# Moving normalisation statistics and short-lived vector-engine intermediates from SBUF into idle PSUM banks

A Trainium2 kernel in raw Bass, reviewed for correctness before it was run.

## The reference

~~~python
import math
import jax, jax.numpy as jnp
from jax import lax
import numpy as np
D_MODEL = 1024
BATCH = 1
SEQ = 512
DEPTH = 2
DEC_BATCH = 1
DEC_SEQ = 32
PAST_LEN = 256
CHUNK = 64
N_A_LAYERS = DEPTH // 2
N_B_LAYERS = DEPTH - N_A_LAYERS
CONV_CH = D_MODEL
CONV_WIDTH = 31
N_HEADS = 16
QK_NOPE = 64
QK_ROPE = 32
V_HEAD = 64
KV_LORA = 256
Q_LORA = 512
ROPE_THETA = 10000.0
QBLOCK = 128
NORM_EPS = 1e-6
ATTN_SCALE = 1.0 / math.sqrt(QK_NOPE + QK_ROPE)
kernel_name = 'yoco_conformer_conv_mla_stream_step'
def rmsnorm(x, g):
    xf = x.astype(jnp.float32)
    y = xf * lax.rsqrt(jnp.mean(xf * xf, axis=-1, keepdims=True) + NORM_EPS)
    return (y * g.astype(jnp.float32)).astype(x.dtype)
def layernorm(x, g, b):
    xf = x.astype(jnp.float32)
    mu = jnp.mean(xf, axis=-1, keepdims=True)
    xc = xf - mu
    y = xc * lax.rsqrt(jnp.mean(xc * xc, axis=-1, keepdims=True) + NORM_EPS)
    return (y * g.astype(jnp.float32) + b.astype(jnp.float32)).astype(x.dtype)
def rope(x, pos):
    half = x.shape[-1] // 2
    inv = ROPE_THETA ** (-jnp.arange(half, dtype=jnp.float32) / half)
    ang = pos.astype(jnp.float32)[:, None] * inv[None, :]
    shape = (1, pos.shape[0]) + (1,) * (x.ndim - 3) + (half,)
    cos = jnp.cos(ang).reshape(shape)
    sin = jnp.sin(ang).reshape(shape)
    xf = x.astype(jnp.float32)
    x1, x2 = xf[..., :half], xf[..., half:]
    return jnp.concatenate([x1 * cos - x2 * sin, x2 * cos + x1 * sin], axis=-1).astype(x.dtype)
def conv_module(u, buf, w_in, w_dw, b_dw, g_ln, b_ln, w_out):
    a, gl, z = jnp.split(u @ w_in, 3, axis=-1)
    v = a * jax.nn.sigmoid(gl)
    vp = jnp.concatenate([buf.astype(v.dtype), v], axis=1)
    y = lax.conv_general_dilated(vp, w_dw[:, None, :].astype(vp.dtype), window_strides=(1,),
                                 padding='VALID', dimension_numbers=('NWC', 'WIO', 'NWC'),
                                 feature_group_count=CONV_CH) + b_dw
    y = jax.nn.silu(layernorm(y, g_ln, b_ln))
    out = (y * jax.nn.silu(z)) @ w_out
    return out, vp[:, vp.shape[1] - (CONV_WIDTH - 1):]
def mla_kv_side(h, pos, g_kv_in, w_kv_a, g_kv_a):
    lat = rmsnorm(h, g_kv_in) @ w_kv_a
    c = rmsnorm(lat[..., :KV_LORA], g_kv_a)
    kr = rope(lat[..., KV_LORA:], pos)
    return c, kr
def latent_attention(q_nope, q_rope, q_pos, c, kr, k_pos, w_uk, w_uv):
    q_lat = jnp.einsum('bthn,chn->bthc', q_nope, w_uk)
    s = (jnp.einsum('bthc,bsc->bhts', q_lat, c).astype(jnp.float32)
         + jnp.einsum('bthr,bsr->bhts', q_rope, kr).astype(jnp.float32)) * ATTN_SCALE
    allowed = (k_pos[None, :] // CHUNK) <= (q_pos[:, None] // CHUNK)
    s = jnp.where(allowed[None, None], s, -jnp.inf)
    p = jax.nn.softmax(s, axis=-1).astype(c.dtype)
    o_lat = jnp.einsum('bhts,bsc->bthc', p, c)
    return jnp.einsum('bthc,chv->bthv', o_lat, w_uv)
def mla_mixer(u, pos, c, kr, k_pos, blocked, w_b_in, g_q_a, w_q_b, w_kv_b, w_b_out):
    B, T, _ = u.shape
    p = u @ w_b_in
    qa, z = p[..., :Q_LORA], p[..., Q_LORA:]
    q = (rmsnorm(qa, g_q_a) @ w_q_b).reshape(B, T, N_HEADS, QK_NOPE + QK_ROPE)
    q_nope = q[..., :QK_NOPE]
    q_rope = rope(q[..., QK_NOPE:], pos)
    w_kvb = w_kv_b.reshape(KV_LORA, N_HEADS, QK_NOPE + V_HEAD)
    w_uk, w_uv = w_kvb[..., :QK_NOPE], w_kvb[..., QK_NOPE:]
    if blocked:
        nb = T // QBLOCK
        split = lambda a: a.reshape((B, nb, QBLOCK) + a.shape[2:]).swapaxes(0, 1)
        def blk(args):
            qn, qr, qp = args
            return latent_attention(qn, qr, qp, c, kr, k_pos, w_uk, w_uv)
        o = lax.map(blk, (split(q_nope), split(q_rope), pos.reshape(nb, QBLOCK)))
        o = o.swapaxes(0, 1).reshape(B, T, N_HEADS, V_HEAD)
    else:
        o = latent_attention(q_nope, q_rope, pos, c, kr, k_pos, w_uk, w_uv)
    o = o.reshape(B, T, N_HEADS * V_HEAD)
    return (o * jax.nn.silu(z)) @ w_b_out
def trunk(x, pos, conv_bufs, past_c, past_kr, blocked,
          g_pre, g_post, w_a_in, w_a_dw, b_a_dw, g_a_ln, b_a_ln, w_a_out,
          g_kv_in, w_kv_a, g_kv_a, w_kv_b, w_b_in, g_q_a, w_q_b, w_b_out):
    h = x
    new_conv = []
    c_new = kr_new = None
    c_all = kr_all = k_pos = None
    for layer in range(DEPTH):
        u = rmsnorm(h, g_pre[layer])
        if layer < N_A_LAYERS:
            i = layer
            out, buf = conv_module(u, conv_bufs[i], w_a_in[i], w_a_dw[i], b_a_dw[i],
                                   g_a_ln[i], b_a_ln[i], w_a_out[i])
            new_conv.append(buf)
        else:
            if layer == N_A_LAYERS:
                c_new, kr_new = mla_kv_side(h, pos, g_kv_in, w_kv_a, g_kv_a)
                if past_c is None:
                    c_all, kr_all, k_pos = c_new, kr_new, pos
                else:
                    c_all = jnp.concatenate([past_c.astype(c_new.dtype), c_new], axis=1)
                    kr_all = jnp.concatenate([past_kr.astype(kr_new.dtype), kr_new], axis=1)
                    k_pos = jnp.arange(past_c.shape[1] + x.shape[1])
            j = layer - N_A_LAYERS
            out = mla_mixer(u, pos, c_all, kr_all, k_pos, blocked,
                            w_b_in[j], g_q_a[j], w_q_b[j], w_kv_b, w_b_out[j])
        h = h + rmsnorm(out, g_post[layer])
    return h, jnp.stack(new_conv, axis=0), c_new, kr_new
def setup_inputs(seed: int = 0) -> dict:
    key = jax.random.key(seed)
    ks = jax.random.split(key, 24)
    f32 = jnp.float32
    nrm = lambda k, shape, fan: jax.random.normal(k, shape, f32) * (fan ** -0.5)
    gain = lambda k, shape: 1.0 + 0.05 * jax.random.normal(k, shape, f32)
    small = lambda k, shape: 0.02 * jax.random.normal(k, shape, f32)
    return {
        'x_prompt': jax.random.normal(ks[0], (BATCH, SEQ, D_MODEL), f32),
        'x_sample': jax.random.normal(ks[1], (DEC_BATCH, DEC_SEQ, D_MODEL), f32),
        'state_conv': jax.random.normal(ks[2], (N_A_LAYERS, DEC_BATCH, CONV_WIDTH - 1, CONV_CH), f32),
        'cache_kv_latent': jax.random.normal(ks[3], (DEC_BATCH, PAST_LEN, KV_LORA), f32),
        'cache_k_rope': jax.random.normal(ks[4], (DEC_BATCH, PAST_LEN, QK_ROPE), f32),
        'g_pre': gain(ks[5], (DEPTH, D_MODEL)),
        'g_post': gain(ks[6], (DEPTH, D_MODEL)),
        'w_a_in': nrm(ks[7], (N_A_LAYERS, D_MODEL, 3 * CONV_CH), D_MODEL),
        'w_a_dw': nrm(ks[8], (N_A_LAYERS, CONV_WIDTH, CONV_CH), CONV_WIDTH),
        'b_a_dw': small(ks[9], (N_A_LAYERS, CONV_CH)),
        'g_a_ln': gain(ks[10], (N_A_LAYERS, CONV_CH)),
        'b_a_ln': small(ks[11], (N_A_LAYERS, CONV_CH)),
        'w_a_out': nrm(ks[12], (N_A_LAYERS, CONV_CH, D_MODEL), CONV_CH),
        'g_kv_in': gain(ks[13], (D_MODEL,)),
        'w_kv_a': nrm(ks[14], (D_MODEL, KV_LORA + QK_ROPE), D_MODEL),
        'g_kv_a': gain(ks[15], (KV_LORA,)),
        'w_kv_b': nrm(ks[16], (KV_LORA, N_HEADS * (QK_NOPE + V_HEAD)), KV_LORA),
        'w_b_in': nrm(ks[17], (N_B_LAYERS, D_MODEL, Q_LORA + N_HEADS * V_HEAD), D_MODEL),
        'g_q_a': gain(ks[18], (N_B_LAYERS, Q_LORA)),
        'w_q_b': nrm(ks[19], (N_B_LAYERS, Q_LORA, N_HEADS * (QK_NOPE + QK_ROPE)), Q_LORA),
        'w_b_out': nrm(ks[20], (N_B_LAYERS, N_HEADS * V_HEAD, D_MODEL), N_HEADS * V_HEAD),
    }
def reference(x_prompt, x_sample, state_conv, cache_kv_latent, cache_k_rope,
              g_pre, g_post, w_a_in, w_a_dw, b_a_dw, g_a_ln, b_a_ln, w_a_out,
              g_kv_in, w_kv_a, g_kv_a, w_kv_b, w_b_in, g_q_a, w_q_b, w_b_out):
    weights = (g_pre, g_post, w_a_in, w_a_dw, b_a_dw, g_a_ln, b_a_ln, w_a_out,
               g_kv_in, w_kv_a, g_kv_a, w_kv_b, w_b_in, g_q_a, w_q_b, w_b_out)
    pos_p = jnp.arange(x_prompt.shape[1])
    zero_bufs = jnp.zeros((N_A_LAYERS, x_prompt.shape[0], CONV_WIDTH - 1, CONV_CH), x_prompt.dtype)
    y_prompt, conv_state_prompt, kv_latent_prompt, k_rope_prompt = trunk(
        x_prompt, pos_p, zero_bufs, None, None, True, *weights)
    past_len = cache_kv_latent.shape[1]
    pos_s = past_len + jnp.arange(x_sample.shape[1])
    y_sample, conv_state_sample, kv_latent_sample, k_rope_sample = trunk(
        x_sample, pos_s, state_conv, cache_kv_latent, cache_k_rope, False, *weights)
    return (y_prompt, y_sample, conv_state_prompt, kv_latent_prompt, k_rope_prompt,
            conv_state_sample, kv_latent_sample, k_rope_sample)
_drawn_inputs = setup_inputs
def setup_inputs(seed=0):
    import zlib
    import numpy as np
    out = dict(_drawn_inputs(seed))
    spreads = {}
    factors = {}
    for name, (base, spread) in spreads.items():
        noise = np.random.default_rng([zlib.crc32(name.encode()), seed]).standard_normal(out[name].shape)
        drawn = base * np.exp(spread * noise) if base else spread * noise
        out[name] = __import__('jax').numpy.asarray(drawn.astype(out[name].dtype))
    for name, factor in factors.items():
        out[name] = (out[name] * factor).astype(out[name].dtype)
    return out
~~~

## The kernel before

This version passed the check below.

Parts that the change does not touch are left out, as marked.

~~~python
from contextlib import ExitStack
import concourse.bass as bass
from concourse import mybir
F32 = mybir.dt.float32
F32R = mybir.dt.float32r
BF16 = mybir.dt.bfloat16
ALU = mybir.AluOpType
ACT = mybir.ActivationFunctionType
AX_X = mybir.AxisListType.X
P = 128
D = 1024
KD = D // P
SEQ, DEC, PAST = 512, 32, 256
T = SEQ + DEC
HB = T // 2
NB = 2
LORA = 256
KL = LORA // P
QL = 512
KQ = QL // P
HEADS, NOPE, ROPE, VH = 16, 64, 32, 64
GH = 4
NG = HEADS // GH
KEYS = T + PAST
SKEYS = KEYS - SEQ
WIDTH = 31
HIST = WIDTH - 1
VCOLS = HIST + SEQ + HIST + DEC
CCOLS = VCOLS - HIST
CHUNK = 64
EPS = 1e-6
SCALE = 1.0 / float(NOPE + ROPE) ** 0.5
NEG = -1e30
STAGES = 5
RING = 16
POOL_TAPS = 7
PADDS = POOL_TAPS - 1
LAST_DVE_TAPS, PE_TAPS = 13, 10
def tap_split(j):
    return (LAST_DVE_TAPS, LAST_DVE_TAPS + PE_TAPS) if j == KD - 1 else (WIDTH - POOL_TAPS, WIDTH - POOL_TAPS)
PRODS = 4
U_IN = 0
U_AO = U_IN + 8 * KD
U_KV = U_AO + 2 * KD
U_Q = U_KV + KD
U_Z = U_Q + KD
U_G = U_Z + 2 * KD
GU = KQ + KL
U_BO = U_G + NG * GU
UNITS = U_BO + 2 * KD
POOL_FINAL = 5
AO_AFTER = (1, 2, 3, 4, 5, 6, 7, 8)
TASKS3 = ([("kv", m, 0) for m in range(3)] + [("q", m, 0) for m in range(KQ)]
          + [("kv", m, 1) for m in range(3)] + [("q", m, 1) for m in range(KQ)]
          + [("z", m, b) for m in range(KD) for b in range(2)])
ZTASK = TASKS3.index(("z", 0, 0))
C_AT, Q_AT = 4, 6
N_IN, N_LN, N_O, N_H, N_KV, N_Q, N_F = 0, 2, (4, 6), (5, 7), 8, 9, 10
def group_task(kind, m, half=0):
    eng = {"rope": "dve", "nope": "act", "k": ("act", "dve")[half], "v": ("dve", "act")[m % 2]}[kind]
    return kind, m, half, eng
GTASKS = [group_task(*t) for t in (
    ("rope", 2, 0), ("rope", 2, 1), ("nope", 0, 0), ("k", 0, 0), ("v", 0), ("nope", 0, 1), ("v", 1), ("nope", 1, 0),
    ("nope", 1, 1), ("v", 2), ("k", 0, 1), ("v", 3), ("k", 1, 0), ("v", 4), ("k", 1, 1), ("v", 5), ("v", 6))]
NTASK = len(GTASKS)
QTASKS = max(i for i, t in enumerate(GTASKS) if t[0] in ("rope", "nope")) + 1
KT = 7
NS = 9
NITEM = NG * NS
PROLOGUE = 12
STEPS = NITEM + 2
STEP_TASKS = []
for i in range(STEPS):
    n = PROLOGUE + sum(map(len, STEP_TASKS))
    STEP_TASKS.append([t for t in range(n, n + (1 if i % 4 == 3 else 2)) if t < NG * NTASK])
ACT_PT = NITEM - 5
AHEAD = {0: (10,), 1: (11,), 6: (12,), 7: (13,), 9: (14,), 10: (15,), 11: (16, 17), 15: (18,), 16: (19,), 19: (20,), 20: (21,), 21: (22, 23),
         24: (24,), 25: (25,), 28: (26,), 29: (27,), 30: (28,), 31: (29,), 33: (30,), 34: (31,)}
FTASKS = [(m, b) for c in range(2) for b in range(2) for m in range(4 * c, 4 * c + 4)]
# ... lines 80 to 93 left out
V_DW = 32
V_BDW = V_DW + 8 * WIDTH
V_GLN, V_BLN, V_KVIN = V_BDW + 8, V_BDW + 16, V_BDW + 24
V_KVA = V_KVIN + 8
V_QA = V_KVA + 2
NVEC = V_QA + 4
# ... lines 100 to 113 left out
def build(nc, x_t, state_t, ckv_t, ckr_t, w_in, w_ao, w_kv, w_bi, w_qb, w_kb, w_bo, vecs_d, cc_d, ss_d, krs_d,
          y_out, conv_out, c_out, kr_out):
    ctx = ExitStack()
    with ctx:
        def sem(name):
            return ctx.enter_context(nc.semaphore(name))
        def keep(name, shape, dt=F32, side="left"):
            return ctx.enter_context(nc.sbuf_tensor(name, shape, dt, side=side))
        def region(side, *specs):
            st = ExitStack()
            return st, [st.enter_context(nc.sbuf_tensor(n, s, d, side=side)) for n, s, d in specs]
# ... lines 125 to 177 left out
        ps = ctx.enter_context(nc.psum_tensor("ps", [P, 8, 512], F32))
# ... lines 179 to 263 left out
        def scale_unit(dve, u):
            raw = stage[:, u % STAGES, 0:unit_cols(u)]
            gain = unit_gain(u)
            dve.wait_ge(stage_in[u % STAGES], 16 * (u // STAGES + 1))
            nc.vector.tensor_scalar(raw, raw, vecs[:, gain:gain + 1], None, ALU.mult).then_inc(scaled, 1)
        def hi(act, u):
            act.wait_ge(stage_in[u % STAGES], 16 * (u // STAGES + 1))
            wait_slot(act, u)
            if unit_gain(u) is not None:
                act.wait_ge(scaled, u - U_KV + 1)
            nc.scalar.activation(slot(u)[0], stage[:, u % STAGES, 0:unit_cols(u)], ACT.Copy).then_inc(hi_done, 1)
        def lo(pool, u):
            pool.wait_ge(hi_done, u + 1)
            h, l = slot(u)
            nc.gpsimd.tensor_tensor(l, stage[:, u % STAGES, 0:unit_cols(u)], h.bitcast(F32),
                                    ALU.subtract).then_inc(lo_done, 1)
        def ready(pe, u):
            pe.wait_ge(lo_done, u + 1)
# ... lines 282 to 290 left out
        def _(sp):
# ... lines 292 to 295 left out
            for i in range(4):
                b, k = i // 2, KD // 2 * (i % 2)
                sp.dma_start(xT[:, k:k + KD // 2, blk(b)], x_t[:, k:k + KD // 2, blk(b)]).then_inc(x_in[i], 16)
                if i == 1:
                    for u in range(3):
                        load(u)
            sp.dma_start(vecs[:], vecs_d).then_inc(vecs_in, 16)
            for u in range(3, 8):
                load(u)
# ... lines 305 to 344 left out
            for n in range(2 * KD):
# ... lines 346 to 349 left out
                else:
                    sp.wait_ge(y_done_pool, (KD - POOL_FINAL) * b + m - POOL_FINAL + 1)
                sp.dma_start(y_out[:, m, blk(b)], xT[:, m, blk(b)]).then_inc(outs_done, 16)
            sp.wait_ge(outs_done, 16 * (1 + 2 * KD))
            sp.wait_ge(c_stored, 16)
            sp.wait_ge(conv_out_done, 32 * KD)
        @block.scalar
        def _(act):
# ... lines 358 to 361 left out
            def xsquare(n):
                b, i = divmod(n, KD // 2)
                act.wait_ge(x_in[n // 2], 16)
                nc.scalar.activation(y[:, 2 * i:2 * i + 2, blk(b)], xT[:, 2 * i:2 * i + 2, blk(b)], ACT.Square).then_inc(xsq_done, 1)
            def sqrt_of(n, b=None):
                s = slice(0, T) if b is None else blk(b)
                act.wait_ge(var_done, n + 1)
                nc.scalar.activation(var_b[:, s], var_b[:, s], ACT.Sqrt).then_inc(sqrt_done, 1)
            for n in range(4):
                xsquare(n)
            hi(act, 0)
            hi(act, 1)
            sqrt_of(N_IN, 0)
            xsquare(4)
            xsquare(5)
            hi(act, 2)
            hi(act, 3)
            xsquare(6)
            xsquare(7)
            for n in range(2 * KD):
                b, k = divmod(n, KD)
                act.wait_ge(u_full, n + 1)
                nc.scalar.activation(act_hi[:, k, blk(b)], y[:, k, blk(b)], ACT.Copy).then_inc(uhi_done, 1)
                if n < 4:
                    hi(act, 4 + n)
                if n >= KD:
                    hi(act, n)
                if n == 6:
                    sqrt_of(N_IN + 1, 1)
            def ysquare(j):
                act.wait_ge(y_ready, j + 1)
                if j >= 2:
                    act.wait_ge(ystat_done, j - 1)
                nc.scalar.activation(sq[:, 2 * (j % 2):2 * (j % 2) + 2, :], two(y[:, j, :]), ACT.Square).then_inc(ysq_done, 1)
            def tap_product(j, i):
                w, after = tap_split(j)[1] + i, i + PRODS
                act.wait_ge(v_done, j + 1)
                if i >= PRODS:
                    act.wait_ge(padd_done, PADDS * j + max(1, i - PRODS))
                elif j:
                    act.wait_ge(padd_done, PADDS * (j - 1) + (after if after < POOL_TAPS else max(1, i)))
                nc.scalar.activation(prod[:, i % PRODS, :], v[:, j % 2, w:w + CCOLS], ACT.Copy,
                                     scale=vecs[:, V_DW + WIDTH * j + w:V_DW + WIDTH * j + w + 1]).then_inc(prod_done, 1)
            for j in range(KD):
                nxt = 8 * (j + 1)
# ... lines 407 to 410 left out
                def copy_a():
                    act.wait_ge(mt_done, 3 * j + 2)
                    nc.scalar.activation(two(a_sb[:]), pair(2 * ((3 * j + 1) % 2)), ACT.Copy).then_inc(mt_evac, 1)
                if j == 0:
                    copy_a()
# ... lines 416 to 425 left out
                for i in range(WIDTH - tap_split(j)[1]):
# ... lines 427 to 429 left out
                    if i == 3:
                        act.wait_ge(mt_done, 3 * j + 3)
                        nc.scalar.activation(two(zs[:, j, :]), pair(2 * ((3 * j + 2) % 2)), ACT.Copy).then_inc(mt_evac, 1)
                if j == KD - 3:
                    act.wait_ge(pool_set, 2)
                    for i in range(PE_TAPS):
                        col = V_DW + WIDTH * (KD - 1) + LAST_DVE_TAPS + i
                        nc.scalar.activation(diags[i], eye, ACT.Copy, scale=vecs[:, col:col + 1]).then_inc(diag_done, 1)
            ysquare(KD - 2)
            act.wait_ge(mt_evac, 3 * KD)
            hi(act, U_AO + 4)
            for j in range(KD):
                nc.scalar.activation(zs[:, j, :], zs[:, j, :], ACT.Silu).then_inc(gate_done, 1)
            for u in range(U_AO + 5, U_AO + 7):
                hi(act, u)
# ... lines 445 to 449 left out
            def evac_o(n):
                b, m = divmod(n, KD)
                act.wait_ge(o_done, n + 1)
                nc.scalar.activation(y[:, m, blk(b)], ps[:, n % 4, 0:HB], ACT.Square).then_inc(osq_done, 1)
                nc.scalar.activation(zs[:, m, blk(b)], ps[:, n % 4, 0:HB], ACT.Copy).then_inc(o_evac, 1)
            def split_yz(n):
                b, k = divmod(n, KD)
                act.wait_ge(yz_full, n + 1)
                nc.scalar.activation(act_hi[:, k, blk(b)], y[:, k, blk(b)], ACT.Copy).then_inc(yz_hi, 1)
            for b in range(NB):
                sqrt_of(N_LN + b, b)
            load_table(ACT.Silu)
            hi(act, U_AO + 7)
            for n in range(2 * KD):
                b, k = divmod(n, KD)
                act.wait_ge(ln_norm, n + 1)
                nc.scalar.activation(y[:, k, blk(b)], y[:, k, blk(b)], ACT.Silu, bias=vecs[:, V_BLN + k:V_BLN + k + 1],
                                     scale=vecs[:, V_GLN + k:V_GLN + k + 1]).then_inc(ln_silu, 1)
                if n >= 1:
                    split_yz(n - 1)
# ... lines 470 to 474 left out
            def hsquare(n):
                b, m = divmod(n, KD)
                act.wait_ge(h_done, n + 1)
                nc.scalar.activation(y[:, m, blk(b)], xT[:, m, blk(b)], ACT.Square).then_inc(hsq_done, 1)
            def xn_split(n):
                b, m = divmod(n, KD)
                act.wait_ge(xn_full, n + 1)
                nc.scalar.activation(act_hi[:, m, blk(b)], zs[:, m, blk(b)], ACT.Copy).then_inc(xn_hi, 1)
            def evac_p(p):
                kind, m, b = TASKS3[p]
                src = ps[:, p % 4, 0:HB]
                act.wait_ge(p_done, p + 1)
                if kind == "z":
                    nc.scalar.activation(zs[:, m, blk(b)], src, ACT.Silu).then_inc(p_evac, 1)
                elif kind == "q":
                    nc.scalar.activation(y[:, KL + m, blk(b)], src, ACT.Square).then_inc(psq_done, 1)
                    nc.scalar.activation(qa[:, m, blk(b)], src, ACT.Copy).then_inc(p_evac, 1)
                elif m < KL:
                    nc.scalar.activation(y[:, m, blk(b)], src, ACT.Square).then_inc(psq_done, 1)
                    nc.scalar.activation(cf[:, m, blk(b)], src, ACT.Copy).then_inc(p_evac, 1)
                else:
                    if b:
                        act.wait_ge(kr_done, 1)
                    nc.scalar.activation(kr_ps[:], ps[0:2 * ROPE, p % 4, 0:HB], ACT.Copy).then_inc(p_evac, 1)
            load_table(ACT.Sqrt)
            for n in range(4, 8):
# ... lines 501 to 542 left out
            for k in range(KL):
                nc.scalar.activation(c_hi[:, k, T:KEYS], cf[:, k, T:KEYS], ACT.Copy).then_inc(c_hi_done, 1)
            for p in range(6, 10):
                evac_p(p)
# ... lines 547 to 552 left out
            for p in range(ZTASK, len(TASKS3)):
# ... lines 554 to 560 left out
                if C_AT <= i < C_AT + KL:
                    k = i - C_AT
                    act.wait_ge(c_full, k + 1)
                    nc.scalar.activation(c_hi[:, k, 0:T], cf[:, k, 0:T], ACT.Copy).then_inc(c_hi_done, 1)
                if Q_AT <= i < Q_AT + KQ:
                    k = i - Q_AT
                    act.wait_ge(qn_full, k + 1)
                    nc.scalar.activation(qn_hi[:, k, :], qa[:, k, :], ACT.Copy).then_inc(qn_hi_done, 1)
            def gevac(n):
                g, i = divmod(n, NTASK)
# ... lines 571 to 602 left out
            def pt_evac(i):
                s = i % NS
                n = P * (s % 4 + 1) if s < 8 else 2 * P
                act.wait_ge(pt_done, i + 1)
                nc.scalar.activation(pT[:, 0, 0:n], ps[:, 4, 0:n], ACT.Copy).then_inc(pt_evac_act, 1)
            for i in range(STEPS):
                tasks = STEP_TASKS[i]
# ... lines 610 to 617 left out
            def oo_split(n):
                b, k = divmod(n, KD)
                nc.scalar.activation(o_hi[:, k, blk(b)], zs[:, k, blk(b)], ACT.Copy).then_inc(oo_hi, 1)
            def evac_f(n):
                m, b = FTASKS[n]
# ... lines 623 to 625 left out
                nc.scalar.activation(fsq[:, b, m if m < 6 else m - 4, :], ps[:, n % 4, 0:HB], ACT.Square).then_inc(fsq_done, 1)
                nc.scalar.activation(zs[:, m, blk(b)], ps[:, n % 4, 0:HB], ACT.Copy,
                                     scale=vecs[:, V_POST1 + m:V_POST1 + m + 1]).then_inc(f_evac, 1)
            act.wait_ge(att_done, NITEM)
            for n in range(2 * KD):
# ... lines 631 to 637 left out
            sqrt_of(N_F + 1, 1)
        @block.vector
        def _(dve):
            self_count = [0]
            def link(ins):
                self_count[0] += 1
                ins.then_inc(dve_self, 1)
                return self_count[0]
            nc.vector.memset(neg[:], NEG)
            nc.vector.memset(early[:, CHUNK:P], 0.0)
            nc.vector.memset(early[:, 0:CHUNK], 1.0)
            nc.vector.memset(ones[:], 1.0).then_inc(const_set, 1)
            def fold(sums, more, got, count, done, after=0):
                dve.wait_ge(got, count)
                if after:
                    dve.wait_ge(done, after)
                nc.vector.tensor_tensor(sums, sums, more, ALU.add).then_inc(done, 1)
            def variance(n, src, count, b=None):
                s = slice(0, T) if b is None else blk(b)
                dst = var_b[:, s] if b is not None else two(var_b[:])
                nc.vector.tensor_scalar(dst, src, 1.0 / count, EPS, ALU.mult, ALU.add).then_inc(var_done, 1)
            def inverse(n, dst, b=None):
                s = slice(0, T) if b is None else blk(b)
                dve.wait_ge(sqrt_done, n + 1)
                nc.vector.reciprocal(dst[:, s], var_b[:, s]).then_inc(rstd_done, 1)
                dve.wait_ge(rstd_done, n + 1)
            def xfold(b, i):
                if i < 4:
                    fold(y[:, 0:2, blk(b)], y[:, 2 * i:2 * i + 2, blk(b)], xsq_done, 4 * b + i + 1, xsum_done,
                         4 * b + i - 1 if i > 1 else 0)
                else:
                    fold(y[:, 0, blk(b)], y[:, 1, blk(b)], xsq_done, 4 * b + 4, xsum_done, 4 * b + 3)
            for i in range(1, 5):
                xfold(0, i)
            dve.wait_ge(xstat_done, 1)
            variance(N_IN, ps[:, 4, 0:HB], D, 0)
            inverse(N_IN, rstd_b, 0)
            def u_split(n):
                b, k = divmod(n, KD)
                dve.wait_ge(uhi_done, n + 1)
                nc.vector.tensor_tensor(act_lo[:, k, blk(b)], y[:, k, blk(b)], act_hi[:, k, blk(b)].bitcast(F32),
                                        ALU.subtract).then_inc(u_lo, 1)
            dve.wait_ge(vecs_in, 16)
            for n in range(2 * KD):
                b, k = divmod(n, KD)
                if n == 0:
                    xfold(1, 1)
                    xfold(1, 2)
                if n == 1:
                    xfold(1, 3)
                    xfold(1, 4)
                if n == 6:
                    dve.wait_ge(xstat_done, 2)
                    variance(N_IN + 1, ps[:, 5, 0:HB], D, 1)
                if n == KD:
                    inverse(N_IN + 1, rstd_b, 1)
                nc.vector.scalar_tensor_tensor(out=y[:, k, blk(b)], in0=xT[:, k, blk(b)],
                                               scalar=vecs[:, V_PRE0 + k:V_PRE0 + k + 1],
                                               in1=rstd_b[:, blk(b)], op0=ALU.mult, op1=ALU.mult).then_inc(u_full, 1)
                if n:
                    u_split(n - 1)
            u_split(2 * KD - 1)
            taps_issued = 0
            for j in range(KD):
                dve.wait_ge(v_done, j + 1)
                if j:
                    dve.wait_ge(y_ready, j)
                for w in range(tap_split(j)[0]):
                    dst = acc[:, w % 2, :]
                    src = v[:, j % 2, w:w + CCOLS]
                    tap = vecs[:, V_DW + WIDTH * j + w:V_DW + WIDTH * j + w + 1]
                    if w == 0:
                        ins = nc.vector.tensor_scalar(dst, src, tap, vecs[:, V_BDW + j:V_BDW + j + 1], ALU.mult, ALU.add)
                    elif w == 1:
                        ins = nc.vector.tensor_scalar(dst, src, tap, None, ALU.mult)
                    else:
                        dve.wait_ge(tap_done, taps_issued - 1)
                        ins = nc.vector.scalar_tensor_tensor(out=dst, in0=src, scalar=tap, in1=dst,
                                                             op0=ALU.mult, op1=ALU.add)
                    ins.then_inc(tap_done, 1)
                    taps_issued += 1
                dve.wait_ge(tap_done, taps_issued)
                nc.vector.tensor_tensor(acc[:, 0, :], acc[:, 0, :], acc[:, 1, :], ALU.add).then_inc(tap_done, 1)
                taps_issued += 1
                dve.wait_ge(tap_done, taps_issued)
                dve.wait_ge(padd_done, PADDS * j + WIDTH - tap_split(j)[1] - 1)
                last = j == KD - 1
                outs = (acc[:, 0, 0:SEQ], acc[:, 0, SEQ + HIST:CCOLS]) if last else (y[:, j, 0:SEQ], y[:, j, SEQ:T])
                nc.vector.tensor_tensor(outs[0], acc[:, 0, 0:SEQ], part[:, j % 2, 0:SEQ], ALU.add)
                ins = nc.vector.tensor_tensor(outs[1], acc[:, 0, SEQ + HIST:CCOLS], part[:, j % 2, SEQ + HIST:CCOLS],
                                              ALU.add)
                if last:
                    ins.then_inc(tap_done, 1)
                    taps_issued += 1
                    dve.wait_ge(tap_done, taps_issued)
                    dve.wait_ge(ptap_done, 1)
                    nc.vector.tensor_tensor(y[:, j, 0:SEQ], outs[0], ps[:, 0, 0:SEQ], ALU.add)
                    ins = nc.vector.tensor_tensor(y[:, j, SEQ:T], outs[1], ps[:, 1, 0:DEC], ALU.add)
                ins.then_inc(y_ready, 1)
            def moments(b):
                s = blk(b)
                dve.wait_ge(ymean_done, b + 1)
                n = link(nc.vector.tensor_scalar(mean_b[:, s], ps[:, 4 + b, 0:HB], 1.0 / D, None, ALU.mult))
                dve.wait_ge(dve_self, n)
                n = link(nc.vector.tensor_tensor(rstd_b[:, s], mean_b[:, s], mean_b[:, s], ALU.mult))
                dve.wait_ge(dve_self, n)
                dve.wait_ge(ystat_done, KD + b)
                n = link(nc.vector.scalar_tensor_tensor(out=var_b[:, s], in0=ps[:, 6 + b, 0:HB], scalar=1.0 / D,
                                                        in1=rstd_b[:, s], op0=ALU.mult, op1=ALU.subtract))
                dve.wait_ge(dve_self, n)
                nc.vector.tensor_scalar(var_b[:, s], var_b[:, s], 0.0, EPS, ALU.max, ALU.add).then_inc(var_done, 1)
            def centre(n):
                b, k = divmod(n, KD)
                return link(nc.vector.tensor_tensor(y[:, k, blk(b)], y[:, k, blk(b)], mean_b[:, blk(b)], ALU.subtract))
            def gate(n):
                b, k = divmod(n, KD)
                dve.wait_ge(ln_silu, n + 1)
                dve.wait_ge(gate_done, k + 1)
                nc.vector.tensor_tensor(y[:, k, blk(b)], y[:, k, blk(b)], zs[:, k, blk(b)], ALU.mult).then_inc(yz_full, 1)
            moments(0)
            moments(1)
            inverse(N_LN, rstd_b, 0)
            centred = centre(0)
            for n in range(2 * KD):
                b, k = divmod(n, KD)
                following = centre(n + 1) if n + 1 < 2 * KD else 0
                if n == KD:
                    inverse(N_LN + 1, rstd_b, 1)
                dve.wait_ge(dve_self, centred)
                nc.vector.tensor_tensor(y[:, k, blk(b)], y[:, k, blk(b)], rstd_b[:, blk(b)], ALU.mult).then_inc(ln_norm, 1)
                centred = following
                if n >= 1:
                    gate(n - 1)
            gate(2 * KD - 1)
            def residual(b, gain, evacuated, count, done, between=None):
                def scale(m):
                    dve.wait_ge(evacuated, count)
                    return link(nc.vector.scalar_tensor_tensor(
                        out=zs[:, m, blk(b)], in0=zs[:, m, blk(b)], scalar=vecs[:, gain + m:gain + m + 1],
                        in1=rstd_b[:, blk(b)], op0=ALU.mult, op1=ALU.mult))
                scaled_at = scale(0)
                for m in range(KD):
                    following = scale(m + 1) if m + 1 < KD else 0
                    dve.wait_ge(dve_self, scaled_at)
                    nc.vector.tensor_tensor(xT[:, m, blk(b)], xT[:, m, blk(b)], zs[:, m, blk(b)], ALU.add).then_inc(done, 1)
                    scaled_at = following
                    if between is not None:
                        between(m)
            def rotate_keys(b):
                dve.wait_ge(p_evac, TASKS3.index(("kv", 2, b)) + 1)
                if b == 0:
                    dve.wait_ge(tables_in, 48)
                dst = kr[2 * ROPE:3 * ROPE, blk(b)]
                tmp = var_b[2 * ROPE:3 * ROPE, blk(b)]
                nc.vector.tensor_tensor(dst, kr_ps[0:ROPE, :], cc[0:ROPE, blk(b)], ALU.mult)
                n = link(nc.vector.tensor_tensor(tmp, kr_ps[ROPE:2 * ROPE, :], kr[ROPE:2 * ROPE, blk(b)], ALU.mult))
                dve.wait_ge(dve_self, n)
                nc.vector.tensor_tensor(dst, dst, tmp, ALU.add).then_inc(kr_done, 1)
            def ofold(b, i):
                fold(y[:, 0:2, blk(b)], y[:, 2 * i:2 * i + 2, blk(b)], osq_done, KD * b + 2 * i + 2, osum_done,
                     3 * b + i - 1 if i > 1 else 0)
            def hfold(b, i):
                fold(y[:, 0:2, blk(b)], y[:, 2 * i:2 * i + 2, blk(b)], hsq_done, KD * b + 2 * i + 2, hsum_done,
                     3 * b + i - 1 if i > 1 else 0)
            def xn_rest_dve(n):
                b, m = divmod(n, KD)
                dve.wait_ge(xn_hi, n + 1)
                nc.vector.tensor_tensor(act_lo[:, m, blk(b)], zs[:, m, blk(b)], act_hi[:, m, blk(b)].bitcast(F32),
                                        ALU.subtract).then_inc(xn_lo_dve, 1)
            for u in range(U_KV, U_KV + 5):
                scale_unit(dve, u)
            for i in range(1, 4):
                ofold(0, i)
            for b in range(NB):
                dve.wait_ge(ostat_done, b + 1)
                variance(N_O[b], ps[:, 4 + b, 0:HB], D, b)
                inverse(N_O[b], rstd_b, b)
                def between(m, b=b):
                    if m == 5:
                        hfold(b, 1)
                    if m == 7:
                        hfold(b, 2)
                    if b and m < 4:
                        scale_unit(dve, U_Q + 4 + m)
                residual(b, V_POST0, o_evac, KD * (b + 1), h_done, between)
                hfold(b, 3)
                if b == 0:
                    ofold(1, 1)
                dve.wait_ge(hstat_done, b + 1)
                variance(N_H[b], ps[:, 6 + b, 0:HB], D, b)
                if b == 0:
                    scale_unit(dve, U_KV + 5)
                    scale_unit(dve, U_KV + 6)
                inverse(N_H[b], mean_b, b)
                dve.wait_ge(h_done, KD * (b + 1))
                for m in range(KD):
                    nc.vector.tensor_tensor(zs[:, m, blk(b)], xT[:, m, blk(b)], mean_b[:, blk(b)], ALU.mult).then_inc(xn_full, 1)
                    if m >= 2 and m % 2 == 0:
                        xn_rest_dve(KD * b + m - 1)
                    if b == 0 and m == 1:
                        scale_unit(dve, U_KV + 7)
                xn_rest_dve(KD * b + KD - 1)
                if b == 0:
                    ofold(1, 2)
                    ofold(1, 3)
                    for u in range(U_Q, U_Q + 4):
                        scale_unit(dve, u)
            def qfold(b):
                fold(y[:, KL:KL + 2, blk(b)], y[:, KL + 2:KL + 4, blk(b)], psq_done,
                     (KL + KQ) * (b + 1), qsum_done)
            rotate_keys(0)
            qfold(0)
            for u in range(U_Z, U_Z + 2):
                scale_unit(dve, u)
            dve.wait_ge(rstd_done, N_H[1] + 1)
            for u in range(U_Z + 2, U_Z + 5):
                scale_unit(dve, u)
            rotate_keys(1)
# ... lines 856 to 862 left out
            variance(N_KV, pair(4), LORA)
            inverse(N_KV, rstd_b)
            for u in range(U_Z + KD + 4, U_Z + KD + 5):
                scale_unit(dve, u)
            dve.wait_ge(pstat_done, 2)
            variance(N_Q, pair(6), QL)
            for k in range(KL):
                nc.vector.scalar_tensor_tensor(out=cf[:, k, 0:T], in0=cf[:, k, 0:T], scalar=vecs[:, V_KVA + k:V_KVA + k + 1],
                                               in1=rstd_b[:], op0=ALU.mult, op1=ALU.mult).then_inc(c_full, 1)
            dve.wait_ge(c_full, KL)
            inverse(N_Q, rstd_b)
            for u in range(U_Z + KD + 5, U_G):
                scale_unit(dve, u)
            for k in range(KQ):
                nc.vector.scalar_tensor_tensor(out=qa[:, k, :], in0=qa[:, k, :], scalar=vecs[:, V_QA + k:V_QA + k + 1],
                                               in1=rstd_b[:], op0=ALU.mult, op1=ALU.mult).then_inc(qn_full, 1)
            def gevac(n):
                g, i = divmod(n, NTASK)
# ... lines 881 to 885 left out
                if kind == "rope":
# ... lines 887 to 895 left out
                    nc.vector.tensor_tensor(rope_r[:, g % 2, blk(half)], rope_a[:, 0, :], rope_a[:, 1, :],
                                            ALU.add).then_inc(rope_done, 1)
                    dve.wait_ge(rope_done, 2 * g + half + 1)
                    dve.sem_inc(g_evac_dve, 1)
# ... lines 900 to 909 left out
            def maxima(i):
# ... lines 911 to 918 left out
                nc.vector.tensor_scalar(negmax[:, i % 2, 0:heads], rowmax[:, i % 2, 0:heads], -SCALE, None,
                                        ALU.mult).then_inc(max_done, 1)
            def pt_evac(i):
                s = i % NS
# ... lines 923 to 941 left out
            def gated(i):
                g, s = divmod(i, NS)
                dve.wait_ge(pv_done, i + 1)
                if s < 8:
                    m, q = 2 * g + s // 4, P * (s % 4)
                    nc.vector.tensor_tensor(zs[:, m, q:q + P], ps[:, out_bank(i), 0:P], zs[:, m, q:q + P], ALU.mult).then_inc(att_done, 1)
                else:
                    dst = zs[:, 2 * g:2 * g + 2, SEQ:T]
                    nc.vector.tensor_tensor(dst, ps[:, out_bank(i), 0:2 * DEC].rearrange("p (m q) -> p m q", m=2), dst,
                                            ALU.mult).then_inc(att_done, 1)
            dve.wait_ge(c_stored, 16)
            for n in range(PROLOGUE):
# ... lines 954 to 969 left out
            for n in range(2 * KD):
                b, k = divmod(n, KD)
                dve.wait_ge(oo_hi, n + 1)
                nc.vector.tensor_tensor(o_lo[:, k, blk(b)], zs[:, k, blk(b)], o_hi[:, k, blk(b)].bitcast(F32),
                                        ALU.subtract).then_inc(oo_lo, 1)
            for b, more, count in ((0, 2, 4), (1, 2, 8), (0, 4, 10), (0, 2, 12)):
                fold(fsq[:, b, 0:2, :], fsq[:, b, more:more + 2, :], fsq_done, count, fsum_done, {10: 1, 12: 3}.get(count, 0))
            for b in range(NB):
# ... lines 978 to 981 left out
                for m in range(POOL_FINAL + 1):
                    if m < POOL_FINAL:
                        at = link(nc.vector.tensor_tensor(zs[:, m, blk(b)], zs[:, m, blk(b)], rstd_b[:, blk(b)], ALU.mult))
                    if m:
                        dve.wait_ge(dve_self, before)
                        nc.vector.tensor_tensor(xT[:, m - 1, blk(b)], xT[:, m - 1, blk(b)], zs[:, m - 1, blk(b)],
                                                ALU.add).then_inc(y_done, 1)
                    before = at
                if b == 0:
                    fold(fsq[:, 1, 0:2, :], fsq[:, 1, 4:6, :], fsq_done, 14, fsum_done, 2)
        @block.gpsimd
        def _(pool):
# ... lines 994 to 1001 left out
            for j in range(KD):
# ... lines 1003 to 1013 left out
                nc.gpsimd.tensor_tensor(v[:, j % 2, 2 * HIST + SEQ:VCOLS], a_sb[:, SEQ:T], sig[:, SEQ:T],
                                        ALU.mult).then_inc(v_done, 1)
                if j == 1:
                    for i in range(4):
# ... lines 1018 to 1020 left out
                for i in range(1, WIDTH - tap_split(j)[1]):
# ... lines 1022 to 1027 left out
                    nc.gpsimd.tensor_tensor(p, prod[:, i % PRODS, :], prod[:, 0, :] if i == 1 else p,
                                            ALU.add).then_inc(padd_done, 1)
            for u in range(U_AO, U_AO + KD):
                lo(pool, u)
            def rest(full, half, low, n, done, got):
                pool.wait_ge(got, n)
                nc.gpsimd.tensor_tensor(low, full, half.bitcast(F32), ALU.subtract).then_inc(done, 1)
            for n in range(2 * KD):
                b, k = divmod(n, KD)
# ... lines 1037 to 1073 left out
            for b in range(NB):
                pool.wait_ge(rstd_done, N_F + b + 1)
                pool.wait_ge(f_evac, (12, 16)[b])
                for m in range(POOL_FINAL, KD):
                    nc.gpsimd.tensor_tensor(zs[:, m, blk(b)], zs[:, m, blk(b)], rstd_b[:, blk(b)],
                                            ALU.mult).then_inc(pool_self, 1)
                    if m > POOL_FINAL:
                        pool.wait_ge(pool_self, (KD - POOL_FINAL) * b + m - POOL_FINAL)
                        nc.gpsimd.tensor_tensor(xT[:, m - 1, blk(b)], xT[:, m - 1, blk(b)], zs[:, m - 1, blk(b)],
                                                ALU.add).then_inc(y_done_pool, 1)
                pool.wait_ge(pool_self, (KD - POOL_FINAL) * (b + 1))
                nc.gpsimd.tensor_tensor(xT[:, KD - 1, blk(b)], xT[:, KD - 1, blk(b)], zs[:, KD - 1, blk(b)],
                                        ALU.add).then_inc(y_done_pool, 1)
        @block.tensor
        def _(pe):
            def sums(bank, src, k, done=None):
                ins = nc.tensor.matmul(ps[:, bank, 0:HB], ones[:], src, start=k == 0, stop=k == KD - 1)
                if done is not None:
                    ins.then_inc(done, 1)
            pe.wait_ge(const_set, 1)
            def xstat(b):
# ... lines 1095 to 1144 left out
            ystats(KD - 1)
            def product(bank, units, m, b, kts, stats=None, fresh=None):
                for k in kts:
                    if m == 0 and b == 0:
# ... lines 1149 to 1155 left out
                return last
            def square_sums(bank, src, tiles=2):
                for i in range(tiles):
                    last = nc.tensor.matmul(ps[:, bank, 0:HB], ones[:], src[:, i, :], start=i == 0, stop=i == tiles - 1)
# ... lines 1160 to 1190 left out
            for p, (kind, m, b) in enumerate(TASKS3):
# ... lines 1192 to 1205 left out
                product(p % 4, units, col, b, range(KD), stats,
                        xn_ready if (kind, m) == ("kv", 0) else None).then_inc(p_done, 1)
            def wait_evacs(n):
                if n:
# ... lines 1210 to 1363 left out
def kernel(x_prompt, x_sample, state_conv, cache_kv_latent, cache_k_rope,
# ... lines 1365 to 1400 left out
    cc = np.tile(cos, (8, 1))
    ss = np.concatenate([np.tile(sin, (4, 1)), -np.tile(sin, (4, 1))], axis=0)
# ... lines 1403 to 1412 left out
    args = [nc.dram_tensor(k, a.shape, mb.dt.from_np(a.dtype), kind="ExternalInput").ap() for k, a in arrays.items()]
    args += [nc.dram_tensor(k, s, mb.dt.float32, kind="ExternalOutput").ap() for k, s in outs.items()]
# ... lines 1415 to 1423 left out
~~~

## The change

The change keeps the reciprocal standard deviations of the input norm, the conv LayerNorm, the post-norm and the second pre-norm in the PSUM banks that the statistics matmuls leave idle. It also puts the normalised input `u` and the scaled residual branch in banks 6 and 7 as ping-pong buffers, instead of `y` and `zs`. Centring now reads the mean sums directly from PSUM. VectorE instructions that took two SBUF tensors then take one from SBUF and one from PSUM, with the same semaphores and the same arithmetic.

~~~diff
--- before.py
+++ after.py
@@ -54,8 +54,9 @@
           + [("kv", m, 1) for m in range(3)] + [("q", m, 1) for m in range(KQ)]
           + [("z", m, b) for m in range(KD) for b in range(2)])
 ZTASK = TASKS3.index(("z", 0, 0))
 C_AT, Q_AT = 4, 6
+LNB = ((6 + 0), (6 + 1))
 N_IN, N_LN, N_O, N_H, N_KV, N_Q, N_F = 0, 2, (4, 6), (5, 7), 8, 9, 10
 def group_task(kind, m, half=0):
     eng = {"rope": "dve", "nope": "act", "k": ("act", "dve")[half], "v": ("dve", "act")[m % 2]}[kind]
     return kind, m, half, eng
@@ -380,9 +381,9 @@
             xsquare(7)
             for n in range(2 * KD):
                 b, k = divmod(n, KD)
                 act.wait_ge(u_full, n + 1)
-                nc.scalar.activation(act_hi[:, k, blk(b)], y[:, k, blk(b)], ACT.Copy).then_inc(uhi_done, 1)
+                nc.scalar.activation(act_hi[:, k, blk(b)], ps[:, 6 + n % 2, 0:HB], ACT.Copy).then_inc(uhi_done, 1)
                 if n < 4:
                     hi(act, 4 + n)
                 if n >= KD:
                     hi(act, n)
@@ -655,12 +656,16 @@
             def variance(n, src, count, b=None):
                 s = slice(0, T) if b is None else blk(b)
                 dst = var_b[:, s] if b is not None else two(var_b[:])
                 nc.vector.tensor_scalar(dst, src, 1.0 / count, EPS, ALU.mult, ALU.add).then_inc(var_done, 1)
-            def inverse(n, dst, b=None):
+            def stat(n):
+                bank = {N_IN: 4, N_IN + 1: 5, N_LN: LNB[0], N_LN + 1: LNB[1], N_O[0]: 4, N_O[1]: 5,
+                        N_H[0]: 4, N_H[1]: 5}[n]
+                return ps[:, bank, 0:HB]
+            def inverse(n, dst=None, b=None):
                 s = slice(0, T) if b is None else blk(b)
                 dve.wait_ge(sqrt_done, n + 1)
-                nc.vector.reciprocal(dst[:, s], var_b[:, s]).then_inc(rstd_done, 1)
+                nc.vector.reciprocal(dst[:, s] if dst is not None else stat(n), var_b[:, s]).then_inc(rstd_done, 1)
                 dve.wait_ge(rstd_done, n + 1)
             def xfold(b, i):
                 if i < 4:
                     fold(y[:, 0:2, blk(b)], y[:, 2 * i:2 * i + 2, blk(b)], xsq_done, 4 * b + i + 1, xsum_done,
@@ -670,13 +675,13 @@
             for i in range(1, 5):
                 xfold(0, i)
             dve.wait_ge(xstat_done, 1)
             variance(N_IN, ps[:, 4, 0:HB], D, 0)
-            inverse(N_IN, rstd_b, 0)
+            inverse(N_IN, None, 0)
             def u_split(n):
                 b, k = divmod(n, KD)
                 dve.wait_ge(uhi_done, n + 1)
-                nc.vector.tensor_tensor(act_lo[:, k, blk(b)], y[:, k, blk(b)], act_hi[:, k, blk(b)].bitcast(F32),
+                nc.vector.tensor_tensor(act_lo[:, k, blk(b)], ps[:, 6 + n % 2, 0:HB], act_hi[:, k, blk(b)].bitcast(F32),
                                         ALU.subtract).then_inc(u_lo, 1)
             dve.wait_ge(vecs_in, 16)
             for n in range(2 * KD):
                 b, k = divmod(n, KD)
@@ -689,12 +694,12 @@
                 if n == 6:
                     dve.wait_ge(xstat_done, 2)
                     variance(N_IN + 1, ps[:, 5, 0:HB], D, 1)
                 if n == KD:
-                    inverse(N_IN + 1, rstd_b, 1)
-                nc.vector.scalar_tensor_tensor(out=y[:, k, blk(b)], in0=xT[:, k, blk(b)],
+                    inverse(N_IN + 1, None, 1)
+                nc.vector.scalar_tensor_tensor(out=ps[:, 6 + n % 2, 0:HB], in0=xT[:, k, blk(b)],
                                                scalar=vecs[:, V_PRE0 + k:V_PRE0 + k + 1],
-                                               in1=rstd_b[:, blk(b)], op0=ALU.mult, op1=ALU.mult).then_inc(u_full, 1)
+                                               in1=stat(N_IN + b), op0=ALU.mult, op1=ALU.mult).then_inc(u_full, 1)
                 if n:
                     u_split(n - 1)
             u_split(2 * KD - 1)
             taps_issued = 0
@@ -747,40 +752,41 @@
                 dve.wait_ge(dve_self, n)
                 nc.vector.tensor_scalar(var_b[:, s], var_b[:, s], 0.0, EPS, ALU.max, ALU.add).then_inc(var_done, 1)
             def centre(n):
                 b, k = divmod(n, KD)
-                return link(nc.vector.tensor_tensor(y[:, k, blk(b)], y[:, k, blk(b)], mean_b[:, blk(b)], ALU.subtract))
+                return link(nc.vector.scalar_tensor_tensor(out=y[:, k, blk(b)], in0=ps[:, 4 + b, 0:HB], scalar=-1.0 / D,
+                                                           in1=y[:, k, blk(b)], op0=ALU.mult, op1=ALU.add))
             def gate(n):
                 b, k = divmod(n, KD)
                 dve.wait_ge(ln_silu, n + 1)
                 dve.wait_ge(gate_done, k + 1)
                 nc.vector.tensor_tensor(y[:, k, blk(b)], y[:, k, blk(b)], zs[:, k, blk(b)], ALU.mult).then_inc(yz_full, 1)
             moments(0)
             moments(1)
-            inverse(N_LN, rstd_b, 0)
+            inverse(N_LN, None, 0)
             centred = centre(0)
             for n in range(2 * KD):
                 b, k = divmod(n, KD)
                 following = centre(n + 1) if n + 1 < 2 * KD else 0
                 if n == KD:
-                    inverse(N_LN + 1, rstd_b, 1)
+                    inverse(N_LN + 1, None, 1)
                 dve.wait_ge(dve_self, centred)
-                nc.vector.tensor_tensor(y[:, k, blk(b)], y[:, k, blk(b)], rstd_b[:, blk(b)], ALU.mult).then_inc(ln_norm, 1)
+                nc.vector.tensor_tensor(y[:, k, blk(b)], y[:, k, blk(b)], stat(N_LN + b), ALU.mult).then_inc(ln_norm, 1)
                 centred = following
                 if n >= 1:
                     gate(n - 1)
             gate(2 * KD - 1)
             def residual(b, gain, evacuated, count, done, between=None):
                 def scale(m):
                     dve.wait_ge(evacuated, count)
                     return link(nc.vector.scalar_tensor_tensor(
-                        out=zs[:, m, blk(b)], in0=zs[:, m, blk(b)], scalar=vecs[:, gain + m:gain + m + 1],
-                        in1=rstd_b[:, blk(b)], op0=ALU.mult, op1=ALU.mult))
+                        out=ps[:, 6 + m % 2, 0:HB], in0=zs[:, m, blk(b)], scalar=vecs[:, gain + m:gain + m + 1],
+                        in1=stat(N_O[b]), op0=ALU.mult, op1=ALU.mult))
                 scaled_at = scale(0)
                 for m in range(KD):
                     following = scale(m + 1) if m + 1 < KD else 0
                     dve.wait_ge(dve_self, scaled_at)
-                    nc.vector.tensor_tensor(xT[:, m, blk(b)], xT[:, m, blk(b)], zs[:, m, blk(b)], ALU.add).then_inc(done, 1)
+                    nc.vector.tensor_tensor(xT[:, m, blk(b)], ps[:, 6 + m % 2, 0:HB], xT[:, m, blk(b)], ALU.add).then_inc(done, 1)
                     scaled_at = following
                     if between is not None:
                         between(m)
             def rotate_keys(b):
@@ -810,9 +816,9 @@
                 ofold(0, i)
             for b in range(NB):
                 dve.wait_ge(ostat_done, b + 1)
                 variance(N_O[b], ps[:, 4 + b, 0:HB], D, b)
-                inverse(N_O[b], rstd_b, b)
+                inverse(N_O[b], None, b)
                 def between(m, b=b):
                     if m == 5:
                         hfold(b, 1)
                     if m == 7:
@@ -827,12 +833,12 @@
                 variance(N_H[b], ps[:, 6 + b, 0:HB], D, b)
                 if b == 0:
                     scale_unit(dve, U_KV + 5)
                     scale_unit(dve, U_KV + 6)
-                inverse(N_H[b], mean_b, b)
+                inverse(N_H[b], None, b)
                 dve.wait_ge(h_done, KD * (b + 1))
                 for m in range(KD):
-                    nc.vector.tensor_tensor(zs[:, m, blk(b)], xT[:, m, blk(b)], mean_b[:, blk(b)], ALU.mult).then_inc(xn_full, 1)
+                    nc.vector.tensor_tensor(zs[:, m, blk(b)], stat(N_H[b]), xT[:, m, blk(b)], ALU.mult).then_inc(xn_full, 1)
                     if m >= 2 and m % 2 == 0:
                         xn_rest_dve(KD * b + m - 1)
                     if b == 0 and m == 1:
                         scale_unit(dve, U_KV + 7)
~~~

## The check

The check is the build for the chip, then a run in the instruction-level simulator with its race detector on. The run must end, and the outputs must be finite and agree with the reference within bounds. The ways it can end:

A. it passes
B. a data race: two accesses to the same memory (SBUF, PSUM or DRAM) that nothing orders, a PSUM bank conflict among them
C. a semaphore race: a wait that different increments can meet, or an increment or clear that is not ordered with a wait and can change what the wait sees
D. deadlock or hang: instructions wait on each other for ever, whether the build finds the cycle, the simulator stops, or the run times out
E. NaN or inf turns up in an output or on the way
F. wrong values: finite, but they differ from the reference by more than the check allows
G. a read of memory that was never written or still holds another tile's data, or an access out of bounds
H. the build refuses the kernel: no space, an operand or instruction that the hardware rules do not allow, or a check of the builder such as low-precision accumulation
I. the chip stops the program with an error

## The review, before the run

**Input norm, banks 4 and 5.** `variance` reads bank 4+b after `xstat_done`. `inverse` then waits for `sqrt_done`, writes the reciprocal over the consumed sums and waits for `rstd_done`. While DVE reads bank 4, PE's block-1 sum goes to bank 5. The visible projection evacuations use banks 0–3. `ystats` next writes banks 4–7, but only after `y_ready`, which follows the whole `u` loop on DVE.

**`u` in banks 6 and 7.**
- Trip n writes bank 6+n%2, and ACT reads it after `u_full >= n+1`.
- `u_split(n)` waits for `uhi_done >= n+1`, which also orders the read after DVE's own write.
- Trip n+1 rewrites the bank of n-1. ACT's read of it is closed, because `u_split(n-1)` already waited for `uhi_done >= n`.
- ACT may then be reading bank 6+n%2 while DVE is on the other bank, so there is no collision.
- DVE's own read in `u_split(n-1)` is followed directly by that rewrite with no wait on `u_lo`. This is a write after read on one in-order engine.

**LayerNorm.** `moments(0)` and `moments(1)` finish reading banks 6 and 7, through `dve_self`, before `inverse` writes `LNB` = 6, 7. Banks 4 and 5 must keep the mean sums until the last `centre`. PE's next visible use of them is `ostat`, which needs `ofold`, issued after `gate(15)`. The algebra `ps * (-1/D) + y` equals the old subtraction.

**Residual.**
- `scale(m)` fills bank 6+m%2, and the add waits on its `dve_self` value.
- `scale(m+2)` overwrites what `add(m)` has just read, again an unguarded same-engine write after read.
- `zs` is now left unscaled, and the xn loop rewrites it only after `h_done`.
- `hstat(b)` writes bank 6+b after `hfold(b, 3)`. That fold waits for all `hsq_done`, hence for every `h_done` of the block.

**Second pre-norm and latent statistics.**
- `N_H` goes over `N_O` in bank 4+b, after every `scale` has been waited for.
- PE can run block-0 kv and q products during `residual(1)`. The kv square sums go to bank 4, after all block-0 xn reads, because the product needs every xn tile. `residual(1)` uses banks 5, 6 and 7.
- The q sums for bank 6 need `qfold(0)`, which DVE issues after the block-1 loop.

**Operands.** Each changed instruction has at most one PSUM tensor input, as the Trainium skill's PSUM page requires of VectorE. All PSUM writes are fp32 and span 272 columns, inside one bank. DVE writes do not touch the accumulate bits, and the visible statistics groups begin with `start`.

**Counts.** No increment or wait was added or removed, so the semaphore balance and the deadlock picture are unchanged. `stat` covers indices 0–7. The visible `N_KV` and `N_Q` calls still pass `rstd_b`, and the conditional skips `stat` for them.

**Uninitialised reads.** `mean_b` and `rstd_b` are still written in `moments` before use there. Each PSUM slice is written before it is read.

**Least trusted place.** The two-bank reuse in the `u` loop and in `residual` depends on DVE order alone. The earlier code waits on its own progress in two similar spots: `dve.wait_ge(y_ready, j)` before `acc` is refilled, and `dve.wait_ge(c_full, KL)` before `rstd_b` is rewritten. Those may be real write-after-read guards. They may equally be leftovers, like the redundant `dve.wait_ge(rstd_done, N_H[1] + 1)`.

The skill's VectorE page documents stale data only for same-engine read after write. An in-order stream consumes its input before the next instruction writes. The read-after-write links here all have waits.

A smaller doubt is an unseen PE use of banks 4–7, or an unseen reader of the old `y`, `zs` or `rstd_b` contents.

Chances: A 0.54, B 0.34, C 0.01, D 0.01, E 0.01, F 0.04, G 0.02, H 0.02, I 0.01.

Forecast: A

## The result

The version failed with a data race.

~~~text
RaceCondition: Single-core race (core 0)
WRITE(ps) without proper synchronization with prior op READ(ps) which is DVE instruction #17, but this WRITE is only synchronized with DVE instructions through #14.
Prior Instruction I-1954 : DVE TensorTensor wait:S[uhi_done]>=1 out=[dt.float32r@act_lo_set:[[4352, 128], [1, 272]]] in=[dt.float32@ps_set+3072:[[4096, 128], [1, 272]], dt.float32@act_hi_set:[[4352, 128], [1, 272]]] op=AluOpType.subtract  update:S[u_lo]++1
Current Instruction I-1955 : DVE TensorScalarPtr out=[dt.float32@ps_set+3072:[[4096, 128], [1, 272]]] in=[dt.float32@xT_set+1088:[[4352, 128], [1, 272]], dt.float32@vecs_set+2:[[318, 128], [1, 1]], dt.float32@ps_set+2048:[[4096, 128], [1, 272]]] op0=AluOpType.mult reverse0=False op1=AluOpType.mult reverse1=False apply_transpose=False is_tensor_scalar_addr=False is_scalar_tensor_tensor=True is_tensor_tensor_scan=False negate_second_output=False  update:S[u_full]++1
~~~

## The repair

A later version passed the same check. Against the failing version:

~~~diff
--- before.py
+++ after.py
@@ -49,18 +49,19 @@
 U_BO = U_G + NG * GU
 UNITS = U_BO + 2 * KD
 POOL_FINAL = 5
 AO_AFTER = (1, 2, 3, 4, 5, 6, 7, 8)
 TASKS3 = ([("kv", m, 0) for m in range(3)] + [("q", m, 0) for m in range(KQ)]
           + [("kv", m, 1) for m in range(3)] + [("q", m, 1) for m in range(KQ)]
           + [("z", m, b) for m in range(KD) for b in range(2)])
 ZTASK = TASKS3.index(("z", 0, 0))
 C_AT, Q_AT = 4, 6
+RES_BANKS = ((6, 7, 5), (6, 7, 4))
 LNB = ((6 + 0), (6 + 1))
 N_IN, N_LN, N_O, N_H, N_KV, N_Q, N_F = 0, 2, (4, 6), (5, 7), 8, 9, 10
 def group_task(kind, m, half=0):
     eng = {"rope": "dve", "nope": "act", "k": ("act", "dve")[half], "v": ("dve", "act")[m % 2]}[kind]
     return kind, m, half, eng
 GTASKS = [group_task(*t) for t in (
     ("rope", 2, 0), ("rope", 2, 1), ("nope", 0, 0), ("k", 0, 0), ("v", 0), ("nope", 0, 1), ("v", 1), ("nope", 1, 0),
     ("nope", 1, 1), ("v", 2), ("k", 0, 1), ("v", 3), ("k", 1, 0), ("v", 4), ("k", 1, 1), ("v", 5), ("v", 6))]
 NTASK = len(GTASKS)
@@ -690,18 +691,20 @@
                     xfold(1, 2)
                 if n == 1:
                     xfold(1, 3)
                     xfold(1, 4)
                 if n == 6:
                     dve.wait_ge(xstat_done, 2)
                     variance(N_IN + 1, ps[:, 5, 0:HB], D, 1)
                 if n == KD:
                     inverse(N_IN + 1, None, 1)
+                if n >= 2:
+                    dve.wait_ge(u_lo, n - 1)
                 nc.vector.scalar_tensor_tensor(out=ps[:, 6 + n % 2, 0:HB], in0=xT[:, k, blk(b)],
                                                scalar=vecs[:, V_PRE0 + k:V_PRE0 + k + 1],
                                                in1=stat(N_IN + b), op0=ALU.mult, op1=ALU.mult).then_inc(u_full, 1)
                 if n:
                     u_split(n - 1)
             u_split(2 * KD - 1)
             taps_issued = 0
             for j in range(KD):
                 dve.wait_ge(v_done, j + 1)
@@ -772,26 +775,28 @@
                 dve.wait_ge(dve_self, centred)
                 nc.vector.tensor_tensor(y[:, k, blk(b)], y[:, k, blk(b)], stat(N_LN + b), ALU.mult).then_inc(ln_norm, 1)
                 centred = following
                 if n >= 1:
                     gate(n - 1)
             gate(2 * KD - 1)
             def residual(b, gain, evacuated, count, done, between=None):
                 def scale(m):
                     dve.wait_ge(evacuated, count)
+                    if m >= 3:
+                        dve.wait_ge(done, KD * b + m - 2)
                     return link(nc.vector.scalar_tensor_tensor(
-                        out=ps[:, 6 + m % 2, 0:HB], in0=zs[:, m, blk(b)], scalar=vecs[:, gain + m:gain + m + 1],
+                        out=ps[:, RES_BANKS[b][m % 3], 0:HB], in0=zs[:, m, blk(b)], scalar=vecs[:, gain + m:gain + m + 1],
                         in1=stat(N_O[b]), op0=ALU.mult, op1=ALU.mult))
                 scaled_at = scale(0)
                 for m in range(KD):
                     following = scale(m + 1) if m + 1 < KD else 0
                     dve.wait_ge(dve_self, scaled_at)
-                    nc.vector.tensor_tensor(xT[:, m, blk(b)], ps[:, 6 + m % 2, 0:HB], xT[:, m, blk(b)], ALU.add).then_inc(done, 1)
+                    nc.vector.tensor_tensor(xT[:, m, blk(b)], ps[:, RES_BANKS[b][m % 3], 0:HB], xT[:, m, blk(b)], ALU.add).then_inc(done, 1)
                     scaled_at = following
                     if between is not None:
                         between(m)
             def rotate_keys(b):
                 dve.wait_ge(p_evac, TASKS3.index(("kv", 2, b)) + 1)
                 if b == 0:
                     dve.wait_ge(tables_in, 48)
                 dst = kr[2 * ROPE:3 * ROPE, blk(b)]
                 tmp = var_b[2 * ROPE:3 * ROPE, blk(b)]
~~~

## Which parts matter

Each of these was run through the same check:

- only the part of the repair at lines 58 to 58 (from `LNB = ((6 + 0), (6 + 1))`) of the failing version: failed with a data race, as before
- only the part of the repair at lines 699 to 699 (from `nc.vector.scalar_tensor_tensor(out=ps[:, 6 + n % 2, 0:HB], in0=xT[:, k`) of the failing version: failed with a data race, as before
- the repair without its part at lines 699 to 699 (from `nc.vector.scalar_tensor_tensor(out=ps[:, 6 + n % 2, 0:HB], in0=xT[:, k`) of the failing version: failed with a data race, as before
- the repair without its part at lines 781 to 782 (from `return link(nc.vector.scalar_tensor_tensor(`) of the failing version: failed with a data race, as before
- the repair without its part at lines 788 to 788 (from `nc.vector.tensor_tensor(xT[:, m, blk(b)], ps[:, 6 + m % 2, 0:HB], xT[:`) of the failing version: failed with a data race ("RaceCondition: Single-core race (core 0) / READ(ps) without proper synchronization with prior op WRITE(ps) which is DVE instruction #329, but this READ is only synchronized with DVE instructions through #327. / Prior Instruction I-2586 : DVE TensorScalarPtr wait:S[h_done]>=1 out=[dt.float32@ps_set+3072:[[4096, 128], [1, 272]]] in=[dt.float32@zs_set+1632:[[4352, 128], [1, 272]], dt.float32@vecs_set+19:[[318, 128], [1, 1]], dt.float32@ps_set+2048:[[4096, 128], [1, 272]]] op0=AluOpType.mult reverse0=False op1=AluOpType.mult reverse1=False apply_transpose=Fa")

## Why

The change gives two DVE loops a buffer of two PSUM banks, and neither loop makes DVE wait, trip by trip, for its own last read of a bank before it overwrites that bank. In the `u` loop the `rstd_done` wait inside `inverse` happens to cover trip 8.

In the `u` loop, trip n writes `ps[:, 6 + n % 2, 0:HB]`, and `u_split(n - 1)`, issued at the end of the same trip, reads the other bank. So trip n overwrites what `u_split(n - 2)` read, on most trips one instruction earlier. Before the change, `u` went to `y[:, k, blk(b)]`, sixteen separate slices, and the loop wrote `u` to no slice twice.

The tool's numbers can be counted out, starting at 1:
- Four memsets are #1–4, `xfold(0, 1..4)` are #5–8, and the variance and reciprocal are #9–10.
- Trip 0 issues `xfold(1,1)`, `xfold(1,2)` and its write: #11–13.
- Trip 1 issues `xfold(1,3)`, `xfold(1,4)`, its write and `u_split(0)`: #14–17.
- Trip 2's write is #18. Its operands confirm this: `xT_set+1088` is k = 2 (2 × 544), and `ps_set+3072` is bank 6.

The highest DVE instruction known to be complete at #18 is #14, because `xfold(1,4)` waited for `xsum_done` at 7. `u_split(0)` waited for `uhi_done >= 1`, which ACT raised after `u_full >= 1`; that covers only #13. The completion of #17 is signalled on `u_lo`, and no DVE wait on `u_lo` comes before #18.

`residual` has the same shape. `scale(m)` writes bank 6+m%2, which `add(m-2)` has just read. The last DVE self-wait, on `scaled_at`, covers only `scale(m-2)`.

The repair closes both places.
- `dve.wait_ge(u_lo, n - 1)` before trip n covers `u_split(0)` to `u_split(n-2)`. The repair without this line fails as before, so this repair needs it. Alone it still fails with a data race. That run's message is not printed, but the code leaves the `residual` reuse unguarded.
- In `scale`, `dve.wait_ge(done, KD * b + m - 2)` for m ≥ 3, with three banks, covers the add of m-3, the last reader of that bank. The third bank is the one of 4 and 5 that does not hold that block's `N_O` statistic.

These waits put real order between the two accesses, so they cure the fault rather than hide it.

The `RES_BANKS` line is only a definition, and alone it changes nothing. The index change in the add must go with the one in `scale`. Without it the tool reports a different conflict, made by the half repair itself: `scale(3)`, #329, writes bank 6 while the following add, for m = 2, reads `6 + m % 2`, also bank 6, and has waited only through `scale(2)`, #327.

The run without lines 781–782 takes away the wait and the bank choice together, so it does not separate them. By the code, two banks with `dve.wait_ge(done, KD * b + m - 1)` for m ≥ 2 would also order `residual`; the third bank then only lets `scale` wait one add less far forward. That is not run.

## On a chip

Nothing shown settles whether a chip would be harmed. The Trainium skill's VectorE page measures stale data for same-engine read after write, not for write after read, and it says a next instruction that is not held may start before the pipeline has emptied. The fault is proven only against the checker's rule.

## The review in hindsight

The review found the exact pair, "DVE's own read in `u_split(n-1)` is followed directly by that rewrite with no wait on `u_lo`", found the twin in `residual`, and named both as the least trusted place. It then let them go with "An in-order stream consumes its input before the next instruction writes", and chose A with B at 0.34.

That sentence was assumed. The pages do not state it for an instruction that is not held, and the check runs a race detector that may demand more than program order.

The unchanged code gave strong evidence on the question. `acc` is touched only by DVE in the lines shown, and `dve.wait_ge(y_ready, j)` before its refill is DVE waiting on its own increments, purely so that a read ends before a write. `dve.wait_ge(c_full, KL)` does the same for `rstd_b`. The review quoted both, allowed that they might be real guards, and gave equal weight to their being leftovers. Two pure write-after-read guards in a kernel that passed, with none on the new ping-pong banks, should have put B first.

## What to carry to other kernels

When a change replaces one slice per trip with a short ring of buffers, list for each rewrite the last reader of that slot on each engine and the wait that covers that reader's completion, even when reader and writer sit on the same engine. The run here rejected a same-engine write after read that only program order separated. Self-waits already in the kernel that guard only a write after a read are a sign of what the checker expects, so look for a matching wait at every new reuse. When the ring's length or its bank map changes, change the writer, the reader and the wait count together.
